# A change to a kernel

A Trainium2 kernel in Tile. Each change is traced through the code before it is run; then its result is given, and at the end why.

## The inputs

From the reference program:

~~~python
D_MODEL = 1024
BATCH = 1
SEQ = 256
DEPTH = 1
GRID_W = 64
CTX_LEN = 256
N_HEADS_M = 4
HEAD_DIM_M = 128
W_M = N_HEADS_M * HEAD_DIM_M
N_HEADS_H = 4
HEAD_DIM_H = 128
W_H = N_HEADS_H * HEAD_DIM_H
CONV_K = 3
CHUNK_M = 64
CHUNK_H = 32
N_EXPERTS = 32
TOP_K = 4
D_EXPERT = D_MODEL
SWIGLU_LIMIT = 7.0
SWIGLU_ALPHA = 1.702
MOE_BLOCK = 256
EPS = 1e-6
SPLIT_SIZES = (2 * W_M, W_M, W_M, W_H, W_H, W_H, 2 * W_H, D_MODEL, D_MODEL, 4 * N_HEADS_M)
SPLIT_POINTS = tuple(np.cumsum(SPLIT_SIZES)[:-1].tolist())
N_IN = int(sum(SPLIT_SIZES))
kernel_name = 'hybrid_mlstm_hgrn2_moe_dit'
_drawn_inputs = setup_inputs
def setup_inputs(seed: int = 0) -> dict:
    key = jax.random.key(seed)
    ks = jax.random.split(key, 32)
    nrm = jax.random.normal
    D, F, E, H = D_MODEL, D_EXPERT, N_EXPERTS, N_HEADS_M
    i_bias = 0.1 * nrm(ks[10], (DEPTH, 2, H))
    f_bias = 3.0 + 3.0 * jax.random.uniform(ks[11], (DEPTH, 2, H))
    b_in = jnp.concatenate([0.02 * nrm(ks[12], (DEPTH, N_IN - 4 * H)),
                            jnp.concatenate([i_bias, f_bias], axis=1).reshape(DEPTH, 4 * H)], axis=-1)
    return {
        'x': nrm(ks[0], (BATCH, SEQ, D)),
        'c': nrm(ks[1], (BATCH, D)),
        'ctx': nrm(ks[2], (BATCH, CTX_LEN, D)),
        'c_ctx': nrm(ks[3], (D,)),
        'w_ada': 0.5 * D ** -0.5 * nrm(ks[4], (DEPTH, D, 6 * D)),
        'b_ada': 0.02 * nrm(ks[5], (DEPTH, 6 * D)),
        'norm_mix_pre': 1.0 + 0.05 * nrm(ks[6], (DEPTH, D)),
        'norm_mix_post': 1.0 + 0.05 * nrm(ks[7], (DEPTH, D)),
        'norm_ffn_pre': 1.0 + 0.05 * nrm(ks[8], (DEPTH, D)),
        'norm_ffn_post': 1.0 + 0.05 * nrm(ks[9], (DEPTH, D)),
        'w_in': D ** -0.5 * nrm(ks[13], (DEPTH, D, N_IN)),
        'b_in': b_in,
        'conv_w': (CONV_K * CONV_K) ** -0.5 * nrm(ks[14], (DEPTH, CONV_K, CONV_K, 2 * W_M)),
        'lb_raw': 0.1 * nrm(ks[15], (DEPTH + 1, 2, W_H)),
        'm_norm': 1.0 + 0.05 * nrm(ks[16], (DEPTH, W_M)),
        'h_norm': 1.0 + 0.05 * nrm(ks[17], (DEPTH, W_H)),
        'w_pa': W_M ** -0.5 * nrm(ks[18], (DEPTH, W_M, D)),
        'w_pb': W_H ** -0.5 * nrm(ks[19], (DEPTH, W_H, D)),
        'w_out': D ** -0.5 * nrm(ks[20], (DEPTH, D, D)),
        'w_router': D ** -0.5 * nrm(ks[21], (DEPTH, D, E)),
        'b_router': 0.01 * nrm(ks[22], (DEPTH, E)),
        'w_gu': D ** -0.5 * nrm(ks[23], (DEPTH, E, D, 2 * F)),
        'b_gu': 0.02 * nrm(ks[24], (DEPTH, E, 2 * F)),
        'w_dn': F ** -0.5 * nrm(ks[25], (DEPTH, E, F, D)),
        'b_dn': 0.02 * nrm(ks[26], (DEPTH, E, D)),
    }
def setup_inputs(seed=0):
    import zlib
    import numpy as np
    out = dict(_drawn_inputs(seed))
    spreads = {}
    factors = {'norm_ffn_post': 3.786, 'lb_raw': 8.0, 'b_router': 4.083, 'b_gu': 8.0, 'b_dn': 8.0}
    for name, (base, spread) in spreads.items():
        noise = np.random.default_rng([zlib.crc32(name.encode()), seed]).standard_normal(out[name].shape)
        drawn = base * np.exp(spread * noise) if base else spread * noise
        out[name] = __import__('jax').numpy.asarray(drawn.astype(out[name].dtype))
    for name, factor in factors.items():
        out[name] = (out[name] * factor).astype(out[name].dtype)
    return out
~~~

## The kernel

This version passes the check below. Parts that the changes do not touch are left out, as marked.

~~~python
from contextlib import ExitStack
import concourse.bass as bass
import concourse.tile as tile
from concourse import mybir
from concourse._compat import with_exitstack
F32 = mybir.dt.float32
F32R = mybir.dt.float32r
BF = mybir.dt.bfloat16
I32 = mybir.dt.int32
U32 = mybir.dt.uint32
AF = mybir.ActivationFunctionType
OP = mybir.AluOpType
AX = mybir.AxisListType
PSUM = bass.MemoryType.PSUM
P = 128
D = 1024
KB = 8
T = 256
NTOK = 512
HM = 4
E = 32
CAP = 64
# ... lines 23 to 44 left out
        same = s // (2 * b) == t // (2 * b)
# ... lines 46 to 54 left out
def layer_kernel(ctx: ExitStack, tc, x, ctxt, w_ada, b_ada, n_mix_post, n_ffn_post, w_in, b_in, w_pa, w_pb, w_out,
                 w_router, b_router, w_gu, b_gu, w_dn, b_dn, consts, vecs, out, dbg=None):
# ... lines 57 to 60 left out
    w_gu, b_gu, w_dn, b_dn = w_gu[0], b_gu[0], w_dn[0], b_dn[0]
    def show(name, ap):
        if dbg is not None and name in dbg:
            nc.gpsimd.dma_start(dbg[name], ap)
    def pool(name, space=None, stack=ctx):
        kw = {} if space is None else {"space": space}
        return stack.enter_context(tc.tile_pool(name=name, bufs=1, reuse_waits="tile", **kw))
# ... lines 68 to 75 left out
    iot = cp.tile([P, CAP], F32, name="iot")
# ... lines 77 to 82 left out
    bgu = cp.tile([P, 512], F32, name="bgu")
# ... lines 84 to 91 left out
    g2n = keep.tile([P, D], F32, name="g2n")
    xr = keep.tile([P, 4 * D], F32, name="xr")
    x1, h2 = (xr[:, i * 2 * D:(i + 1) * 2 * D].rearrange("p (c d) -> p c d", c=2) for i in range(2))
    hmh = keep.tile([P, 4 * 512], F32, name="hmh")
    h_m, h_h = (hmh[:, i * D:(i + 1) * D].rearrange("p (c f) -> p c f", c=2) for i in range(2))
# ... lines 97 to 99 left out
    psm = pst.enter_context(tc.tile_pool(name="psm", bufs=1, space=PSUM, side="right", reuse_waits="tile"))
# ... lines 101 to 144 left out
    mrow = bgu
    def ada_cols(i):
        t = sp.tile([P, KB, 512], F32, name="aw", tag="aw", bufs=2)
        for h in range(2):
            nc.sync.dma_start(t[:, :, 256 * h:256 * h + 256], w_ada[:, D * h + 256 * i:D * h + 256 * i + 256]
# ... lines 150 to 161 left out
    def ada_load(c0, k):
        w = raw_tile()
        nc.sync.dma_start(w, w_ada[k * P:(k + 1) * P, c0:c0 + 2048])
        return w
    def ada_mm(bank, w, k):
        for j in range(4):
            nc.tensor.matmul(bank[32 * j:32 * j + 32, :], cs[:, k, :], w[:, 512 * j:512 * j + 512],
                             start=(k == 0), stop=(k == KB - 1), skip_group_check=True)
    banks = []
    def mm_bank():
        banks.append("mm" if len(banks) % 3 < 2 or ada_runs else "am")
        return pmm.tile([P, 512], F32, name="mm", tag=banks[-1], bufs=2 if banks[-1] == "mm" else 1)
    def half(w_, k0, nk, c0, n):
        def load(w=None):
            w = raw_tile() if w is None else w
            nc.sync.dma_start(w.rearrange("p (k f) -> p k f", f=n),
                              w_[k0 * P:(k0 + nk) * P, c0:c0 + n].rearrange("(k p) f -> p k f", p=P))
# ... lines 179 to 214 left out
    def rstd_begin(dst, src, n):
# ... lines 216 to 218 left out
        nc.scalar.activation(dst, src, AF.Ln, bias=eps, scale=1.0 / n)
# ... lines 220 to 242 left out
    def normalised(toks, r):
        sl = ss[:, 2 * r:2 * r + 2]
        with after(sqs[-2:]):
            ex = rstd_of(sl, sl, D)
# ... lines 247 to 260 left out
    def modulate(r, ks=range(KB)):
# ... lines 262 to 266 left out
        for g, pair in enumerate(pairs):
            for k in pair:
                nc.vector.tensor_scalar(xh[:, k, sl], xs[:, k], scc[:, r, k:k + 1], shc[:, r, k:k + 1], op0=OP.mult,
                                        op1=OP.add)
                last_xs[:] = [nc.scalar.activation(xs[:, k], xs[:, k], AF.Identity, scale=scc[:, r, k:k + 1],
                                                   bias=shc[:, r, k:k + 1])]
# ... lines 273 to 275 left out
    def win(c0):
        return half(w_in, 0, KB, c0, 256)
# ... lines 278 to 286 left out
    def ada_a(i):
        bank = psm.tile([P, 512], F32, name="ada", tag="O", bufs=1)
        for s in range(2):
            for j in range(4):
                nc.tensor.matmul(bank[32 * j:32 * j + 32, :], cs[:, 2 * j + s, :], ada_w[i][:, 2 * j + s],
                                 start=(s == 0), stop=(s == 1), skip_group_check=True)
        nc.vector.tensor_copy(mrow, bank)
    def ada_b(i, between=lambda: None):
# ... lines 295 to 299 left out
        col = lambda c0: cols[:, c0 + 2 * i:c0 + 2 * i + 2][:, None, :].to_broadcast([P, 2, 2])
# ... lines 301 to 306 left out
    def first_mm(u, i):
        for k in (2 * i, 2 * i + 1):
            for j in range(2):
                cs_ = slice(j * P, (j + 1) * P)
                for n, (a, b) in enumerate(((0, 0), (0, 1), (1, 0))):
                    nc.tensor.matmul(fb[u][:, j * T:(j + 1) * T], fw[u][1 + a][:, k, cs_], (xh, xl)[b][:, k, 0:T],
                                     start=(k + j + n == 0), stop=(k == KB - 1 and n == 2), skip_group_check=True)
# ... lines 314 to 321 left out
    with tc.manual_schedule():
# ... lines 323 to 330 left out
        ctmp = xr[:, 0:3 * D].rearrange("p (c d) -> p c d", c=3)
# ... lines 332 to 403 left out
    def ev_hq(j):
        def ev(b):
            nc.scalar.activation(hqT[:, j], b[:, 0:T], AF.Identity, bias=bi(HQ + j * P))
# ... lines 407 to 414 left out
    def ev_hf(r):
        def ev(b):
            if r % 4 < 2:
                sig.append(nc.scalar.activation(lf[r], b, AF.Sigmoid, bias=bi(HF + r * P)))
                sig.append(nc.scalar.activation(kk[r], b, AF.Sigmoid, bias=nb[:, r:r + 1], scale=-1.0))
            else:
                nc.scalar.activation(lf[r], b, AF.Identity, bias=bi(HF + r * P))
        return ev
    def ev_hi(cc):
        def ev(b, i):
            nc.vector.tensor_add(hi_sb[:, 2 * i:2 * i + 2, cc * 256:(cc + 1) * 256], b.rearrange("p (c f) -> p c f", c=2),
                                 bvi[:, 1:2, cc * 256:(cc + 1) * 256].to_broadcast([P, 2, 256]))
        return ev
    def log_f(r):
        nc.scalar.activation(lf[r], lf[r], AF.Ln, scale=olb[:, r:r + 1], bias=lb[:, r:r + 1])
# ... lines 430 to 440 left out
    def hgrn_head(h):
# ... lines 442 to 446 left out
        G = hq_.tile([P, 2, T], F32, name="G", tag="G_", bufs=1)
        nc.gpsimd.memset(G[:, 0, T - 1:T], 0.0)
        nc.gpsimd.memset(G[:, 1, 0:1], 0.0)
        one = cons1[:, 0:T - 1]
        nc.vector.tensor_tensor_scan(G[:, 0, 0:T - 1][:, ::-1], one, lf[rl[0]][:, T + 1:NTOK][:, ::-1], 0.0, OP.mult, OP.add)
        nc.vector.tensor_tensor_scan(G[:, 1, 1:T], one, lf[rl[1]][:, T:NTOK - 1], 0.0, OP.mult, OP.add)
        hexp.append(nc.scalar.activation(G, G, AF.Exp))
        for d in range(2):
            nc.gpsimd.tensor_tensor(G[:, d], G[:, d], kk[rl[d]][:, T:NTOK], op=OP.mult)
# ... lines 456 to 461 left out
        for d in range(2):
            qh, kh = (1, 0) if d == 0 else (0, 1)
            for li, B in enumerate(LEVELS):
# ... lines 465 to 468 left out
                ref = ref.to_broadcast([P, n, B])
# ... lines 470 to 472 left out
            first, last = (0, 1) if d == 0 else (1, 0)
# ... lines 474 to 476 left out
            hexp.append(nc.scalar.activation(Y[:, d, 2], A[:, d, last * P:(last + 1) * P], AF.Exp, bias=end))
            hexp.append(nc.scalar.activation(Y[:, d, 3], A[:, d, first * P:(first + 1) * P], AF.Exp, scale=-1.0, bias=end))
            nc.gpsimd.tensor_tensor(Y[:, d, 0:2], Y[:, d, 0:2], q2, op=OP.mult)
            nc.gpsimd.tensor_tensor(Y[:, d, 2], Y[:, d, 2], q2[:, last], op=OP.mult)
# ... lines 481 to 493 left out
        for d in range(2):
            for ch in range(2):
                nc.tensor.transpose(tr[:, d, ch], G[:, d, ch * P:(ch + 1) * P], ident)
# ... lines 497 to 508 left out
        for ch in range(2):
# ... lines 510 to 521 left out
        for ch in range(2):
# ... lines 523 to 539 left out
        for ch in range(2):
# ... lines 541 to 547 left out
    def ev_conv(blk, with_ctx):
        wcol = lambda t: cols2[:, CONV + 8 * t + blk:CONV + 8 * t + blk + 1]
        def ev(b):
            im, ci = img[blk % 4], cim[blk % 2]
            nc.scalar.activation(im[:, 1:5, 1:65], b[:, 0:T].rearrange("p (r w) -> p r w", w=64), AF.Identity,
                                 bias=bi(blk * P))
            if with_ctx:
                nc.scalar.activation(ci[:, 1:257], b[:, T:NTOK], AF.Identity, bias=bi(blk * P))
# ... lines 556 to 576 left out
    def mlstm_pool():
# ... lines 578 to 580 left out
        M["one"] = one1[0:R36].to_broadcast([R36, NTOK])
# ... lines 582 to 584 left out
    def gates():
# ... lines 586 to 607 left out
        nc.scalar.activation(ga_, ga_, AF.Ln, bias=1.0)
# ... lines 609 to 620 left out
        for d in range(2):
            nc.sync.dma_start(dr[d], ga_[32 * d:32 * d + 4, T * (1 - d):T * (2 - d)])
            nc.sync.dma_start(M["nm"][:, d], bass.AP(tensor=dr.tensor, offset=dr.offset + D * d, ap=[[0, P], [1, D]])
# ... lines 624 to 630 left out
    def silu_qk():
# ... lines 632 to 635 left out
        for h in range(HM):
            for a, n, sc in ((qT[:, h], T, float(P) ** -0.5), (kT[:, h], NTOK, None)):
# ... lines 638 to 640 left out
                if sc is None:
                    nc.vector.tensor_mul(a, a, g)
                else:
                    nc.vector.scalar_tensor_tensor(a, a, sc, g, op0=OP.mult, op1=OP.mult)
# ... lines 645 to 657 left out
    def mlstm_head(h):
# ... lines 659 to 661 left out
        for ch in range(2):
            nc.tensor.matmul(sA[:, ch], kT[:, h, T + ch * P:T + (ch + 1) * P], qT[:, h], start=True, stop=True)
        for ch in range(2):
# ... lines 665 to 667 left out
        for d in range(2):
            nc.vector.tensor_tensor(nx[:, d, 0:3:2], nm[:, d].rearrange("p (c t) -> p c t", c=2),
                                    cmask[:, d:d + 1].to_broadcast([P, 2, P]), op=OP.add)
            nc.vector.tensor_copy(nx[:, d, 1], nm[:, d, (1 - d) * P:(2 - d) * P])
        yield
        W = []
        for d in range(2):
            wt = mp.tile([P, 7, P], F32, name="wt", tag=f"wt{d}", bufs=1)
            for ch in range(2):
                exps.append(nc.scalar.activation(wt[:, 2 * ch:2 * ch + 2], nm[:, d].rearrange("p (c t) -> p c t", c=2),
                                                 AF.Exp, bias=g_col(d, 0, True, ch, h)))
            lo, hi = ((4, 6), (6, 7)) if d == 0 else ((4, 5), (5, 7))
            for ch, (a, z) in enumerate((lo, hi)):
                exps.append(nc.scalar.activation(wt[:, a:z], nx[:, d, a - 4:z - 4], AF.Exp, bias=g_col(d, 0, False, ch, h)))
# ... lines 682 to 689 left out
            W.append(wt)
        yield
        for tch in range(2):
            o = psm.tile([P, 2, P + 1], F32, name="mo_", tag="O", bufs=1)
            for d in range(2):
                wt = W[d]
# ... lines 696 to 715 left out
    def late_pool():
# ... lines 717 to 723 left out
        L["ga"], L["gb"] = (xr[:, i * 2 * D:(i + 1) * 2 * D].rearrange("p (k t) -> p k t", t=T) for i in range(2))
        L["g1n"] = lp.tile([P, D], F32, name="g1n")
# ... lines 726 to 740 left out
    def router_columns():
        t = psm.tile([P, 4, P], F32, name="s2t", tag="tr", bufs=1)
        ji = lambda a: a.rearrange("p (j i) -> p j i", j=2)
        for hf, rows_, dst in ((0, slice(64, 128, 32), s2c), (1, slice(0, 64, 32), a2c)):
            for i in range(4):
                nc.tensor.transpose(t[:, i], block_of(ada_sb[:, hf], i), ident)
            nc.vector.tensor_copy(ji(dst), t[:, :, rows_].rearrange("p i j -> p j i"))
        nc.vector.scalar_tensor_tensor(a2c, a2c, 1.0, cols[:, N_FFN:N_FFN + KB], op0=OP.add, op1=OP.mult)
        b = psm.tile([P, E], F32, name="sbp", tag="tr", bufs=1)
        for k in range(KB):
            nc.tensor.matmul(b, s2c[:, k:k + 1].to_broadcast([P, P]), wr_sb[:, k], start=(k == 0), stop=(k == KB - 1))
        nc.vector.tensor_add(br_sb, br_sb, b)
        nc.vector.tensor_tensor(wr_sb, wr_sb, a2c[:, :, None].to_broadcast([P, KB, E]), op=OP.mult)
    def ada_rows():
# ... lines 755 to 758 left out
        for i, dst, vec in ((0, L["g1n"], n_mix_post[0]), (3, g2n, n_ffn_post[0])):
            nc.sync.dma_start(dst, bass.AP(tensor=dr.tensor, offset=dr.offset + 1024 * i, ap=[[0, P], [1, D]]))
            nrm = M["mp"].tile([P, D], F32, name="nrm", tag="wt1")
            nc.sync.dma_start(nrm, bcast_rows(vec, D))
            nc.vector.tensor_mul(dst, dst, nrm)
    def ev_gate(n, c0, blk):
        def ev(b):
            nc.scalar.activation(L[n][:, blk], b[:, 0:T], AF.Identity, bias=bi(c0 + blk * P))
        return ev
    units = []
    def unit(load, run, before=None, after_=None):
# ... lines 770 to 839 left out
    for c0, n, cnt_ in ((HG, "hg", 2), (MO, "mo", 2), (GA, "ga", 4), (GB, "gb", 4)):
        for cc in range(cnt_):
            unit(win(c0 + 256 * cc), blocks_T(T, ev_gate(n, c0, 2 * cc), ev_gate(n, c0, 2 * cc + 1)),
# ... lines 843 to 848 left out
    def small_loads():
# ... lines 850 to 855 left out
        for dst, c0 in ((tri, C_TRI), (idb, C_ID), (iot, C_IOT), (ecol, C_ROW)):
            nc.gpsimd.tensor_copy(dst, tmp[:, c0:c0 + dst.shape[-1]])
        nc.sync.dma_start(wr_sb.rearrange("p (i j) e -> p i j e", j=4), w_router.rearrange("(i p j) e -> p i j e", p=P, j=4))
        nc.sync.dma_start(br_sb, bcast_rows(b_router, E))
        nc.sync.dma_start(bgu, b_gu.rearrange("e (j f) -> (e j) f", f=512))
# ... lines 861 to 881 left out
    hq_ = hg2.enter_context(tc.tile_pool(name="hq_", bufs=1, side="right", reuse_waits="tile"))
# ... lines 883 to 894 left out
    wr1 = wr2 = None
# ... lines 896 to 899 left out
    turn = [(e + E // 2) % E for e in range(E)]
    HV = 12
    HD = 3
    EH = turn[HV]
    def chunk(dtype=F32):
        n_chunk[0] += 1
        i = order[(n_chunk[0] - 1) % len(order)]
        return (wr1 if i < 3 else wr2 if i < 8 else fxh).tile([P, 4096], dtype, name="wc", tag=f"c{i}")
    def rows_of(w, e, r0, n):
        return w[e, r0:r0 + n, :] if type(e) is int else w[bass.ds(e, 1), r0:r0 + n, :].rearrange("o r f -> (o r) f")
    def load_gu(e, i, fill=True):
        t = chunk().rearrange("p (k f) -> p k f", k=2)
        rows_ = rows_of(w_gu, e, 512 * (i // 2), 512).rearrange("(p k) f -> p k f", k=4)[:, 2 * (i % 2):2 * (i % 2) + 2]
        part = lambda j, n=1: nc.sync.dma_start(t[:, j:j + n], rows_[:, j:j + n])
        if fill:
            part(0, 2)
        return t if fill else (t, part)
    def load_dn(e, i, n=4, blocks=False):
        t = chunk().rearrange("p (k f) -> p k f", k=4)
        rows_ = rows_of(w_dn, e, 512 * i, 512).rearrange("(k p) f -> p k f" if blocks else "(p k) f -> p k f", k=4)
        for j in range(0, 4, n):
            nc.sync.dma_start(t[:, j:j + n], rows_[:, j:j + n])
# ... lines 922 to 925 left out
    def first_gu(i, j):
        if len(gu_first) <= i:
            first_loads[i] = load_gu(turn[0], i, False)
# ... lines 929 to 940 left out
                (21, 1): ((first_merge, 0),),
                (22, 0): ((first_gu, 2, 1),),
                (22, 1): ((first_merge, 1),)}
    for i, u in enumerate(units[1:], 1):
        ada_runs[:] = [0] if (i, 0) in rest_at or (i, 1) in rest_at else []
        if u[2]:
            u[2]()
        cur, nxt = nxt, prep(units[i + 1] if i + 1 < len(units) else (lambda: mraw[0],))
        for j, blk in enumerate(u[1](*cur)):
            blk()
            for _ in range(rest_at.get((i, j), 0)):
                next(rest)
            if len(convs) > 2 or i > 0 and convs:
                with after(mods[-1:]):
                    convs.pop(0)()
            step(2 if work and len(work) <= 2 or i > 11 else 1)
            for f, *args in load_at.get((i, j), ()):
                if not gu_first:
                    step(100)
                    M["stack"].close()
                    vps.close()
                    fps.close()
                    wr1 = pool("wr1", stack=moe)
                    rl = pool("rl", stack=moe)
                    hb0, hb2 = (rl.tile([P, 2, D], BF, name=n) for n in ("hb0", "hb2"))
                f(*args)
        if u[3]:
            u[3]()
        if i == 1:
            with after(sig[-1:] + tps[-1:]):
                bounds()
        if i == 2:
            small_loads()
    step(100)
    wout = [half(w_out, 0, KB, 256 * i, 256) for i in range(4)]
    mcur = nxt
    gga, ggb = L["ga"], L["gb"]
    aT = [(L["aT"][:, 0, i], L["aT"][:, 1, i]) for i in range(2)]
    hand = tc.manual_schedule()
    hand.__enter__()
    yh, yl = (xl.rearrange("p k t -> p (k t)")[:, i * 2 * D:(i + 1) * 2 * D].rearrange("p (k t) -> p k t", t=T)
              for i in range(2))
    wo = [None] * 4
    def split_out(q_, hl_, eng, w):
        nc.scalar.copy(hl_[0], w)
        eng.tensor_tensor(hl_[1], w, hl_[0].bitcast(F32), op=OP.subtract)
# ... lines 987 to 997 stand in the diff
        for blk in blks:
            low_part(blk)
    def load_out(q_, t):
        nc.sync.dma_start(t.rearrange("p (k f) -> p k f", k=KB),
                          w_out[:, 256 * q_:256 * q_ + 256].rearrange("(k p) f -> p k f", p=P))
    for n_ in range(4):
        q_, i = divmod(n_, 2)
        if n_ < 3:
            mnxt = prep(((lambda: mraw[1], merges[2], lambda: hmh)[n_],))
        else:
            split_out(0, split_tiles(), nc.vector, w0)
        if n_ == 0:
            for j in range(2):
                nc.scalar.activation(ggb[:, 4 * j:4 * j + 4], ggb[:, 4 * j:4 * j + 4], AF.Sigmoid)
            nc.scalar.preload_act_table_set("natural_log_exp_and_others")
        elif n_ == 1:
            merges[3](hmh)
        elif n_ == 2:
            w0 = wout[0]()
            load_out(2, L["moh"].rearrange("p a k t -> p (a k t)"))
            load_part(0)
            w1 = wout[1]()
            load_part(1)
            load_out(3, hmh)
            parts_of(blks)
        wh_, wl_ = [a.rearrange("p (k f) -> p k f", k=HM) for a in mcur]
        g = (gga, ggb)[i]
        blks = [slice(4 * q_ + 2 * j2, 4 * q_ + 2 * j2 + 2) for j2 in range(2)]
        for j2, blk in enumerate(blks):
            b = mm_bank()
            for j in range(2):
                cs_ = slice((2 * j2 + j) * P, (2 * j2 + j + 1) * P)
                mm3(b[:, j * T:(j + 1) * T], [(wh_[:, k, cs_], wl_[:, k, cs_]) for k in range(HM)],
                    [(aT[i][0][:, k], aT[i][1][:, k]) for k in range(HM)], 0)
            nc.vector.tensor_mul(g[:, blk], b.rearrange("p (j t) -> p j t", t=T), g[:, blk])
            if i:
                nc.vector.tensor_add(gga[:, blk], gga[:, blk], ggb[:, blk])
        mcur = mnxt
    parts_of(blks)
    split_out(1, split_tiles(), nc.vector, w1)
    nc.sync.dma_start(x1, x.rearrange("(t p) d -> p t d", p=P))
    a = L["aT"].rearrange("p i a k t -> p (i a k t)")
    split_out(2, [a[:, 0:2048], a[:, 2048:4096]], nc.vector, L["moh"].rearrange("p a k t -> p (a k t)"))
    split_out(3, split_tiles(), nc.gpsimd, hmh)
    halves_ = [slice(512 * hf, 512 * hf + 512) for hf in range(2)]
    ybuf = L["moh"].rearrange("p a k t -> p (a k t)").rearrange("p (c d) -> p c d", c=2)
# ... lines 1044 to 1049 left out
    def terms(ch, q_, part, ks):
# ... lines 1051 to 1054 left out
        for k in ks:
            nc.tensor.matmul(b[:, (q_ % 2) * 256:(q_ % 2) * 256 + 256], (yh, yl)[l][:, k, toks_[ch]], wo[q_][r][:, k],
                             start=(part == 0 and k == 0), stop=(part == 2 and k == KB - 1), skip_group_check=True)
    def leave(ch, hf, between=lambda: None):
# ... lines 1059 to 1063 left out
    def first_norm(ch):
        r1 = yss[:, ch:ch + 1]
        nc.vector.tensor_add(r1, ys2[:, ch, 0:1], ys2[:, ch, 1:2])
        return rstd_begin(r1, r1, D)
# ... lines 1068 to 1070 left out
    def second_norm(ch):
        r2 = yss[:, 2 + ch:3 + ch]
        nc.vector.tensor_add(r2, xs2[:, ch, 0:1], xs2[:, ch, 1:2])
        return rstd_begin(r2, r2, D)
# ... lines 1075 to 1078 left out
        for ch in range(2):
            terms(ch, 0, part, six)
    for ch in range(2):
# ... lines 1082 to 1084 left out
        for ch in range(2):
# ... lines 1086 to 1093 left out
        for part in range(3):
            terms(1, q_, part, range(KB))
    end1()
    for hf in range(2):
        residual(0, hf)
        squares(0, hf)
    end2 = second_norm(0)
    xT = [[hmh[:, g * 512:(g + 1) * 512].rearrange("p (k t) -> p k t", t=P) for g in range(2)] for ch in range(2)]
    trT = ada_sb[:, 1, 0:2 * P]
    lsum = ada_sb[:, 1, 256:320].rearrange("p (c e) -> p c e", c=2)
    lg = rl.tile([P, 2, E], F32, name="lg")
    top = rl.tile([P, 2, 8], F32, name="top")
    idx = rl.tile([P, 2, 8], U32, name="idx")
    idf = rl.tile([P, 2, 8], F32, name="idf")
    mbf = rl.tile([P, 2, E], BF, name="mbf")
    R = rl.tile([P, 2, E], F32, name="R")
    cnt = rl.tile([P, E], I32, name="cnt")
    cmax = rl.tile([P, 1], I32, name="cmax")
    eq = hmh[:, 1792:2048].rearrange("p (c j e) -> p c j e", c=2, j=4)
    oh0 = hmh[:, 1024:1088].bitcast(BF).rearrange("p (c s) -> p c s", c=2)
    hb = [hb0, hb1, hb2]
    big = hmh[:, 1152:1216].rearrange("p (c e) -> p c e", c=2)
    lgs = [None, None]
    def turned(ch, g):
        tr = psm.tile([P, 4, P], F32, name="trr", tag="A", bufs=2)
        for k in range(4):
            nc.tensor.transpose(tr[:, k], block_of(x1[:, ch], 4 * g + k), ident)
        return tr
    def logits(ch):
        lT = psm.tile([P, P], F32, name="lT", tag="O", bufs=1)
        for g in range(2):
            for k in range(4):
                nc.tensor.matmul(lT[32 * k:32 * k + 32], wr_sb[:, 4 * g + k], xT[ch][g][:, k], start=(g == 0),
                                 stop=(g == 1), skip_group_check=True)
        return lT
    def logits_back(ch, lT):
        l_sb = trT[:, ch * P:(ch + 1) * P]
        nc.scalar.copy(l_sb, lT)
        lgs[ch] = psm.tile([P, 4, E], F32, name="lgs", tag="tr", bufs=1)
        nc.tensor.transpose(lgs[ch].rearrange("p k e -> p (k e)"), l_sb, ident)
    def select(ch):
        nc.vector.tensor_reduce(lsum[:, ch], lgs[ch].rearrange("p k e -> p e k"), AX.X, OP.add)
        nc.vector.scalar_tensor_tensor(lg[:, ch], lsum[:, ch], yss[:, 2 + ch:3 + ch], br_sb, op0=OP.mult, op1=OP.add)
        nc.vector.max(top[:, ch], lg[:, ch])
        nc.vector.max_index(idx[:, ch], top[:, ch], lg[:, ch])
        nc.vector.tensor_copy(idf[:, ch], idx[:, ch])
        nc.vector.tensor_tensor(eq[:, ch], ecol[:, None, :].to_broadcast([P, 4, E]),
# ... lines 1141 to 1158 stand in the diff
        nc.vector.tensor_scalar(oh0[:, ch], iot, R[:, ch, turn[0]:turn[0] + 1], None, op0=OP.is_equal)
    paired = lambda a, ch, hf: a[:, ch, halves_[hf]].rearrange("p (q j) -> p j q", j=4)
    blocks4 = lambda a, ch, hf: a[:, ch, halves_[hf]].rearrange("p (j q) -> p j q", j=4)
    def part(i, ch, hf, eng=nc.scalar):
        d, h, x_, r2 = blocks4(hb[i], ch, hf), paired(h2, ch, hf), paired(x1, ch, hf), yss[:, 2 + ch:3 + ch]
        if i == 2:
            eng.tensor_tensor(d, h, blocks4(hb1, ch, hf), op=OP.subtract)
        elif i == 1:
            nc.scalar.copy(d, h)
        else:
            nc.scalar.activation(d, x_, AF.Identity, scale=r2)
    def rest(ch, hf, eng):
        h, x_, r2, h0 = paired(h2, ch, hf), paired(x1, ch, hf), yss[:, 2 + ch:3 + ch], blocks4(hb0, ch, hf)
        if eng is nc.vector:
            eng.scalar_tensor_tensor(h, x_, r2, h0, op0=OP.mult, op1=OP.subtract)
        else:
            eng.tensor_scalar(h, x_, r2, None, op0=OP.mult)
            eng.tensor_tensor(h, h, h0, op=OP.subtract)
    def first_tokens(ch):
        for i in range(3):
            for k in range(KB):
                nc.tensor.matmul(xp[:, k], hb[i][:, ch, k * P:(k + 1) * P], oh0[:, ch],
                                 start=(ch == 0 and i == 0 and k == 0), stop=(ch == 1 and i == 2), skip_group_check=True)
    def modulated(xg, xp):
        for k in range(KB):
            nc.scalar.activation(xg[:, k], xp[:, k], AF.Identity, scale=a2c[:, k:k + 1], bias=s2c[:, k:k + 1])
    t00, t01 = turned(0, 0), turned(0, 1)
    end2()
    end1 = leave(1, 1, lambda: first_norm(1))
    pmm_.close()
    pb = pool("pb", PSUM, moe)
    nc.scalar.copy(xT[0][0], t00)
    nc.scalar.copy(xT[0][1], t01)
    part(0, 0, 0)
    rest(0, 0, nc.gpsimd)
    lT = logits(0)
    end1()
    residual(1, 0)
    squares(1, 0)
    t10 = turned(1, 0)
    logits_back(0, lT)
    residual(1, 1)
    squares(1, 1)
    t11 = turned(1, 1)
    nc.vector.tensor_copy(xT[1][0], t10)
    end2 = second_norm(1)
    nc.scalar.copy(xT[1][1], t11)
# ... lines 1206 to 1212 left out
    xp = px.tile([P, KB, CAP], F32, name="xp", tag="xp")
    nc.tensor.matmul(rk[:, 0], tri, mbf[:, 0], start=True, stop=True)
    banks = biases(turn[0], sel=ident)
# ... lines 1216 to 1234 left out
    for ch in range(2):
        nc.vector.tensor_scalar(oh1[:, ch], iot, R[:, ch, turn[1]:turn[1] + 1], None, op0=OP.is_equal)
# ... lines 1237 to 1239 left out
    for ch in range(2):
# ... lines 1241 to 1247 left out
    rt = mo = rpool("rt", moe)
# ... lines 1249 to 1262 left out
    early = slice(turn[0], turn[0] + HD)
# ... lines 1264 to 1274 left out
    def exchanged(dst, src):
        nc.vector.tensor_tensor(t2, src, mk[:, None, :].to_broadcast([P, 2, E]), op=OP.mult)
        nc.vector.tensor_reduce(mf, t2, AX.X, OP.add)
        nc.vector.tensor_tensor(t2, src, nk[:, None, :].to_broadcast([P, 2, E]), op=OP.mult)
        for ch in range(2):
            nc.vector.scalar_tensor_tensor(dst[:, ch, 0:E], mk, src[:, ch, EH:EH + 1], t2[:, ch], op0=OP.mult, op1=OP.add)
        nc.vector.tensor_copy(dst[:, :, EH], mf)
        nc.vector.tensor_scalar(dst[:, :, E], mf, -float(CAP) if dst is Rv else 0.0, None, op0=OP.add)
    exchanged(Rv, R)
    nc.vector.tensor_scalar(mk64, mk, float(CAP), float(CAP), op0=OP.mult, op1=OP.add)
# ... lines 1285 to 1288 left out
    for ch in range(2):
# ... lines 1290 to 1292 left out
    m4 = mk[:, :, None].to_broadcast([P, E, 4])
    nc.vector.tensor_tensor(t4, id4, m4, op=OP.mult)
    nc.vector.tensor_reduce(im, t4.rearrange("p e j -> p j e"), AX.X, OP.add)
    nc.vector.tensor_tensor(pk4, id4, nk[:, :, None].to_broadcast([P, E, 4]), op=OP.mult)
    nc.vector.tensor_tensor(t4, id4[:, EH:EH + 1].to_broadcast([P, E, 4]), m4, op=OP.mult)
# ... lines 1298 to 1300 left out
    for ch in range(2):
        nc.scalar.activation(tw[:, ch], top[:, ch, 0:4], AF.Exp, bias=tsm[:, ch:ch + 1])
    nc.vector.tensor_reduce(tsm, tw, AX.X, OP.add)
    nc.vector.reciprocal(tsm, tsm)
    for ch in range(2):
        nc.vector.tensor_scalar(tw[:, ch], tw[:, ch], tsm[:, ch:ch + 1], None, op0=OP.mult)
    nc.vector.tensor_tensor(eq, eq, tw[:, :, :, None].to_broadcast(shape), op=OP.mult)
# ... lines 1308 to 1312 left out
    pm = moe.enter_context(tc.tile_pool(name="pm", bufs=1, space=PSUM, side="right", reuse_waits="tile"))
# ... lines 1314 to 1316 left out
    def weights_T():
        wtp = pm.tile([P, T], F32, name="wtp", tag="sc", bufs=2)
        for ch in range(2):
            nc.tensor.transpose(wtp[:, ch * P:(ch + 1) * P], wT4[:, ch].rearrange("p j e -> p (j e)"), ident)
        nc.vector.tensor_copy(wT, wtp)
    def bias_mm(q_, bank):
        b = bank.rearrange("p (c f) -> p c f", c=2)
        ps_ = slice(32 * q_, 32 * q_ + 32)
        for ch in range(2):
# ... lines 1326 to 1330 left out
    def load_gus(e, last=False):
        gu = []
        while len(gu) < 4:
            t, part_ = load_gu(e, len(gu), False)
            if last:
# ... lines 1336 to 1339 left out
            gu.append(t)
        return gu
    def load_dns(e, last=False):
        return [load_dn(e, i, 1 if last and i else 4) for i in range(2)]
    def selection(col, n=CAP, R=Rv):
        oh = mo.tile([P, 2, n], BF, name="oh", tag="oh", bufs=2)
        for ch in range(2):
            nc.vector.tensor_scalar(oh[:, ch], iot[:, 0:n], R[:, ch, col:col + 1], None, op0=OP.is_equal)
        return oh
    def gather(oh, n=CAP, at=0):
        xp = px.tile([P, KB, n], F32, name="xp", tag="xp")
        for k in range(KB):
            i = 0
            for ch in range(2):
                for part in hb:
                    nc.tensor.matmul(xp[:, k], part[:, ch, k * P:(k + 1) * P], oh[:, ch], start=(i == 0), stop=(i == 5))
                    i += 1
        if n < CAP:
            xg = scr[3][:, 0:KB * n].rearrange("p (k c) -> p k c", k=KB)
        else:
            xg = hm4[at % 2].rearrange("p (k c) -> p k c", k=KB)
        modulated(xg, xp)
        return xg
    def slots(oh, n=CAP):
        op_ = pm.tile([P, T], BF, name="op_", tag="ot")
        for ch in range(2):
            for g in range(P // n):
                nc.tensor.transpose(op_[n * g:n * g + n, ch * P:(ch + 1) * P], oh[:, ch], idb)
        ohT = mo.tile([P, T], F32R, name="ohT", tag=f"ohT{n}", bufs=2 if n == CAP else 1)
        nc.vector.tensor_copy(ohT, op_)
        return ohT
    def products(banks, gu, xg, ks, n=CAP):
        G = P // n
        W = D // G
        for k in ks:
            rows_ = gu[k // 2][k % 2] if type(gu[k // 2]) is list else gu[k // 2][:, k % 2]
            for u in range(2):
                for g in range(G):
                    c0 = D * u + W * g
                    nc.tensor.matmul(banks[u][n * g:n * g + n, :], xg[:, k], rows_[:, c0:c0 + W],
                                     start=False, stop=(k == KB - 1), skip_group_check=True)
    def gated(banks, n=CAP, last=False):
        W = D * n // P
        g, u, s = [a[:, 0:W] for a in scr[0:3]]
        cut = (lambda a, i: a.rearrange("p (q j) -> p q j", j=4)[:, :, 2 * i:2 * i + 2]) if last else lambda a, i: a
        for i in range(1 + last):
            g_, s_ = cut(g, i), cut(s, i)
            nc.vector.tensor_scalar(g_, cut(banks[0], i), 7.0, None, op0=OP.min)
            nc.scalar.activation(s_, g_, AF.Sigmoid, scale=1.702)
        for i in range(1 + last):
            g_, u_, s_ = cut(g, i), cut(u, i), cut(s, i)
            nc.vector.tensor_scalar(u_, cut(banks[1], i), 7.0, -7.0, op0=OP.min, op1=OP.max)
            nc.vector.scalar_tensor_tensor(u_, u_, 1.0, g_, op0=OP.add, op1=OP.mult)
            nc.vector.tensor_mul(u_, u_, s_)
        return u
    def act_steps(u, n=CAP, parts=2):
        G = P // n
        J = KB // G
        aT_ = hm4[2][:, 0:J * P].rearrange("p (j g c) -> p j g c", j=J, g=G)
        tp = pm.tile([P, J, G, n], F32, name="tpa", tag="tpa")
        for i in range(parts):
            js = range(i * J // parts, (i + 1) * J // parts)
            for j in js:
                u_ = u[:, j::4] if n == CAP else u[:, j * P:(j + 1) * P]
                nc.tensor.transpose(tp[:, j].rearrange("p g c -> p (g c)"), u_, ident)
            js = slice(js[0], js[-1] + 1)
            nc.scalar.activation(aT_[:, js], tp[:, js], AF.Identity)
            yield aT_
    def act_T(u, n=CAP):
        return next(act_steps(u, n, 1))
    ys = [mo.tile([P, 512], F32R, name=f"ys{i}") for i in range(2)]
    def two_parts(b):
        nc.scalar.copy(ys[0], b)
        nc.vector.tensor_sub(ys[1], b, ys[0].bitcast(F32))
    def down(dn, aT_, tag="dn"):
        b = pb.tile([P, 512], F32, name="dnl", tag=tag)
        for g in range(2):
            for j in range(4):
                for hf in range(2):
                    nc.tensor.matmul(b[64 * hf:64 * hf + 64, :], aT_[:, j, g], dn[g][:, j, hf * 512:hf * 512 + 512],
                                     start=(g == 0 and j == 0), stop=(g == 1 and j == 3), skip_group_check=True)
        return b
    def scatter(col, ohT, ch, first=False):
        s = [pm.tile([P, 512], F32, name="sc", tag="sc", bufs=2) for hf in range(2)]
        for i in range(2):
            for hf in range(2):
                ps_ = slice(64 * hf, 64 * hf + 64)
                nc.tensor.matmul(s[hf], ohT[ps_, ch * P:(ch + 1) * P], ys[i][ps_], start=(i == 0), stop=(i == 1))
        for hf in range(2):
            dst = acc[:, ch, hf * 512:hf * 512 + 512]
            if first:
                nc.vector.tensor_scalar(dst, s[hf], wv[:, ch, col:col + 1], None, op0=OP.mult)
            else:
                nc.vector.scalar_tensor_tensor(dst, s[hf], wv[:, ch, col:col + 1], dst, op0=OP.mult, op1=OP.add)
    def more_slots(e, gu, dn, first):
        n = 32
        if first:
            nc.vector.tensor_scalar(R[:, :, e], R[:, :, e], -float(first), None, op0=OP.add)
        oh = selection(e, n, R)
        xg, ohT = gather(oh, n), slots(oh, n)
        banks = biases(e, n, ident)
        products(banks, gu, xg, range(KB), n)
        aT_ = act_T(gated(banks, n), n)
        for hf in range(2):
            b = pb.tile([P, 512], F32, name="dn", tag="dn")
            for j in range(2):
                for g in range(4):
                    i = 2 * g + j
                    nc.tensor.matmul(b[n * g:n * g + n, :], aT_[:, j, g], dn[i // 4][:, i % 4, hf * 512:hf * 512 + 512],
                                     start=(j == 0), stop=(j == 1), skip_group_check=True)
            two_parts(b)
            for ch in range(2):
                s = pm.tile([P, 512], F32, name="sc", tag="sc", bufs=2)
                for i in range(2):
                    nc.tensor.matmul(s, ohT[:, ch * P:(ch + 1) * P], ys[i], start=(i == 0), stop=(i == 1))
                dst = acc[:, ch, hf * 512:hf * 512 + 512]
                nc.vector.scalar_tensor_tensor(dst, s, wsel[:, ch, e:e + 1], dst, op0=OP.mult, op1=OP.add)
    def scatter_last(e, b, ohT, ys):
        estack.append(exp_table([nc.scalar.copy(ys[0], b)]))
        nc.vector.tensor_sub(ys[1], b, ys[0].bitcast(F32))
        for ch in range(2):
            for hf in range(2):
                ps_ = slice(64 * hf, 64 * hf + 64)
                p_, t = ((pm, "sc"), (pm, "sc"), (pb, "pu"), (pb, "dn"))[2 * ch + hf]
                s = p_.tile([P, 512], F32, name="sc", tag=t, bufs=1 + (t == "sc"))
                for i in range(2):
                    nc.tensor.matmul(s, ohT[ps_, ch * P:(ch + 1) * P], ys[i][ps_], start=(i == 0), stop=(i == 1))
                dst = acc[:, ch, hf * 512:hf * 512 + 512]
                nc.vector.scalar_tensor_tensor(dst, s, wv[:, ch, e:e + 1], dst, op0=OP.mult, op1=OP.add)
                nc.scalar.activation(s, dst, AF.Square, accum_out=yss[:, 2 * ch + hf:2 * ch + hf + 1])
                if ch == 0:
                    nc.gpsimd.tensor_tensor(scr[hf], dst, g2n[:, hf * 512:hf * 512 + 512], op=OP.mult)
        for hf in range(2):
            hs_ = slice(512 * hf, 512 * hf + 512)
            nc.vector.scalar_tensor_tensor(scr[2 + hf], acc[:, 1, hs_], 1.0, g2n[:, hs_], op0=OP.mult, op1=OP.mult)
    def count(src, engines=mybir.ALL_ENGINES):
# ... lines 1476 to 1483 stand in the diff
            first_dn.append(load_dn(turn[0], len(first_dn)))
        else:
            nc.sync.dma_start(gu_first[3][what], w_gu[turn[0], 514 + what:1024:4, :])
    loaded = [(gu_first, first_dn), (gu_second, load_dns(turn[1]))]
    visits = [(e, e) for e in turn]
    visits.insert(HV + 1, (EH, E))
    NV = len(visits)
    prev = None
    xgs, ohs, ohTs = {0: xg}, {1: oh1}, {0: ohT}
    for n, (e, col) in enumerate(visits):
        final = n == NV - 1
        if n >= 2 and col < E:
            number = e if n < HD else nc.values_load(emi[0:1, e:e + 1], engines=[mybir.EngineType.SP], min_val=0, max_val=E - 1)
            loaded.append((load_gus(number, final), load_dns(number, final)))
        elif n >= 2:
            loaded.append(loaded[-1])
        gu, dn = loaded[n]
        if final:
            most = nc.values_load(cmax[0:1, 0:1], min_val=-2 * CAP, max_val=T)
        if n == NE:
            nc.gpsimd.tensor_copy(wT4, wsel.unsqueeze(2).to_broadcast([P, 2, 4, E]))
            for q_ in range(4):
# ... lines 1506 to 1534 stand in the diff
                pass
            for q_ in range(2):
                sum_bias(2 + q_, spare[q_])
            y = down(dn, aT_, "pg")
            break
        if n + 2 < NV:
            xgs[n + 2] = gather(ohs[n + 2], at=n + 2)
        prev = (col, dn, u)
    hand.__exit__(None, None, None)
    y_slot = chunk(F32R)
    ys_last = [y_slot[:, i * 512:i * 512 + 512] for i in range(2)]
    order = [order[n % NR] for n in range(6 * E, 6 * E + NR - 3)]
    with tc.If(most > 0):
        for e in turn:
            with tc.If(nc.values_load(cnt[0:1, e:e + 1], min_val=0, max_val=T) > 0):
                gu, dn = [load_gu(e, i) for i in range(4)], [load_dn(e, i, blocks=True) for i in range(2)]
                for i in range((T - CAP) // 32):
                    more_slots(e, gu, dn, 32 if i else 0)
    scatter_last(turn[-1], y, ohTs[NV - 1], ys_last)
    with tc.manual_schedule():
        ends = []
        for ch in range(2):
            r = yss[:, 4 + ch:5 + ch]
            nc.vector.tensor_add(r, yss[:, 2 * ch:2 * ch + 1], yss[:, 2 * ch + 1:2 * ch + 2])
            ends.append(rstd_begin(r, r, D))
        for ch in range(2):
            ends[ch]()
            for hf in range(2):
                hs_ = slice(512 * hf, 512 * hf + 512)
                nc.vector.scalar_tensor_tensor(x1[:, ch, hs_], scr[2 * ch + hf], yss[:, 4 + ch:5 + ch], x1[:, ch, hs_],
                                               op0=OP.mult, op1=OP.add)
                nc.sync.dma_start(out[ch * P:(ch + 1) * P, hs_], x1[:, ch, hs_])
    estack.pop().close()
    moe.close()
_INS = ["x", "ctx", "w_ada", "b_ada", "norm_mix_post", "norm_ffn_post", "w_in", "b_in", "w_pa", "w_pb", "w_out", "w_router",
        "b_router", "w_gu", "b_gu", "w_dn", "b_dn"]
_OUTS = [((1, 256, 1024), "float32")]
def _arrays(inputs):
    import numpy as np
    a = {n: np.ascontiguousarray(inputs[n]) for n in _INS}
    a["consts"] = _constants()
    rows = lambda *ns: np.concatenate([np.asarray(inputs[n]).reshape(-1)[:MG if n == "b_in" else None].reshape(-1, P) for n in ns])
    v = np.zeros((P, 3 * P + 2), np.float32)
    v[:108, 0:P] = rows("b_ada", "norm_mix_pre", "b_in")
    v[108:116, 0:P] = np.asarray(inputs["norm_ffn_pre"]).reshape(2, P, 4).transpose(0, 2, 1).reshape(8, P)
    v[:112, P:2 * P] = rows("conv_w", "lb_raw", "m_norm", "h_norm", "c", "c_ctx")
# ... lines 1581 to 1586 left out
def kernel(**inputs):
# ... lines 1588 to 1593 left out
    arrays, args = {}, []
    for name, a in _arrays(inputs).items():
        arrays[f"in_{name}_dram"] = a
        args.append(nc.dram_tensor(f"in_{name}_dram", a.shape, _mybir.dt.from_np(a.dtype), kind="ExternalInput").ap())
    for i, (shape, dtype) in enumerate(_OUTS):
        dt = _mybir.dt.from_np(_np.dtype(dtype))
        args.append(nc.dram_tensor(f"out_{i}_dram", shape, dt, kind="ExternalOutput").ap())
    with _tile.TileContext(nc) as tc:
        layer_kernel(tc, *args)
    r = _run(nc, [arrays], core_ids=[0])
    return r.results[0]["out_0_dram"]
~~~

## The check

Each version is built for the chip and then run in the instruction-level simulator with its race detector on. The run must end, and the outputs must be finite and agree with the reference within bounds. A version can fail by a data race, a semaphore race, a deadlock, NaN or inf, wrong values, a read of memory that it has not written, or a refusal by the build. The simulator fills memory that was never written with NaN and refuses most reads of bytes that still belong to an earlier tile. Tile gives a tile its slot at its first write; tiles of one tag take their slots in the order in which the code first writes them, while other ready work may be reordered; a deadlock over slots is found when the kernel is built. The race detector takes semaphore waits and drains, with what follows from them, as order. Queue order serves between TensorE's matmuls and transposes, except in the row-tile case below; on another engine it does not order a compute instruction's write after an earlier compute instruction's read, whatever the distance. It also counts as data races, when nothing orders them, two engines on one PSUM bank and 32-partition quadrant, reads included; two matmuls from different row tiles of one tiling mode into one bank and quadrant; and two Pool instructions in which different Q7 cores both read or both write the same 16 partitions, the cores being counted from each operand's start partition. A wait on an engine's compute instruction covers its earlier compute instructions. Most reads of SBUF or PSUM bytes last written under another tensor's name are refused, padding included.

## Change 1, to the kernel above

~~~diff
--- before.py
+++ after.py
@@ -987,11 +987,8 @@
         wo[q_] = [a.rearrange("p (k f) -> p k f", k=KB) for a in hl_]
     def low_part(blk):
         nc.vector.tensor_sub(yl[:, blk], gga[:, blk], yh[:, blk].bitcast(F32))
-    t = chunk().rearrange("p (k f) -> p k f", k=4)
-    first_dn = [t]
-    def load_part(j, t=t):
-        rows_ = rows_of(w_dn, turn[0], 0, 512).rearrange("(p k) f -> p k f", k=4)
-        nc.sync.dma_start(t[:, 2 * j:2 * j + 2], rows_[:, 2 * j:2 * j + 2])
+    t, load_part = load_gu(turn[1], 0, False)
+    gu_second = [t]
     def parts_of(blks):
         for blk in blks:
             nc.scalar.copy(yh[:, blk], gga[:, blk])
@@ -1141,18 +1138,19 @@
                                 idf[:, ch, 0:4, None].to_broadcast([P, 4, E]), op=OP.is_equal)
         with nc.allow_low_precision("sums of at most one 1"):
             nc.vector.tensor_reduce(mbf[:, ch], eq[:, ch].rearrange("p j e -> p e j"), AX.X, OP.add)
-    def biases(e, n=CAP, sel=None):
+    def bias(u, e, n=CAP, sel=None):
         G = P // n
         W = D // G
-        banks = [p_.tile([P, 512], F32, name=t, tag=t, bufs=1 + (t == "sc"))[:, 0:W]
-                 for p_, t in (((pb, "pg"), (pb, "pu")) if n == CAP else ((pb, "dn"), (pm, "sc")))]
+        p_, t = (((pb, "pg"), (pb, "pu")) if n == CAP else ((pb, "dn"), (pm, "sc")))[u]
+        bank = p_.tile([P, 512], F32, name=t, tag=t, bufs=1 + (t == "sc"))[:, 0:W]
         sel = pk if sel is None else sel
-        for u in range(2):
-            for g in range(G):
-                j, c0 = divmod(D * u + W * g, 512)
-                nc.tensor.matmul(banks[u][n * g:n * g + n, :], sel[:, 4 * e + j:4 * e + j + 1].to_broadcast([P, n]),
-                                 bgu[:, c0:c0 + W], start=True, stop=False, skip_group_check=True)
-        return banks
+        for g in range(G):
+            j, c0 = divmod(D * u + W * g, 512)
+            nc.tensor.matmul(bank[n * g:n * g + n, :], sel[:, 4 * e + j:4 * e + j + 1].to_broadcast([P, n]),
+                             bgu[:, c0:c0 + W], start=True, stop=False, skip_group_check=True)
+        return bank
+    def biases(*args, **kw):
+        return [bias(u, *args, **kw) for u in range(2)]
     def token_slots(ch):
         nc.vector.tensor_scalar(big[:, ch], mbf[:, ch], -BIG, BIG, op0=OP.mult, op1=OP.add)
         nc.vector.tensor_add(R[:, ch], rk[:, ch], big[:, ch])
@@ -1476,8 +1474,8 @@
         return nc.values_load(src, engines=engines, min_val=0, max_val=T + CAP)
     ohT = slots(oh0)
     gu_first.append([scr_, xr[:, 2 * D:4 * D]])
-    gu_second = []
-    for what in ("down", "second", 0, "second", "second", 1, "second"):
+    first_dn = []
+    for what in ("second", "second", 0, "second", "down", "down", 1):
         if what == "second":
             gu_second.append(load_gu(turn[1], len(gu_second)))
         elif what == "down":
@@ -1506,29 +1504,41 @@
                 nc.gpsimd.dma_start(bdn[32 * q_:32 * q_ + 32], b_dn[:, 256 * q_:256 * q_ + 256])
         if prev:
             pcol, pdn, pu = prev
+            banks = [bias(0, e)]
             aT_ = act_T(pu)
-            banks = biases(e)
+            banks.append(bias(1, e))
             if n == NV - 5:
                 weights_T()
             if NV - 4 <= n < NV - 2:
                 sum_bias(n % 2, bias_mm(n % 2, pm.tile([P, 512], F32, name="b", tag="sc", bufs=2)))
+            if n > 1:
+                two_parts(down(pdn, aT_))
+        if n + 2 < NV and n < 2:
+            ohs[n + 2] = selection(visits[n + 2][1])
+        if n > 1:
+            products(banks, gu, xgs[n], range(0, 2))
+            scatter(pcol, ohTs[n - 1], 0)
+            if n + 2 < NV:
+                ohs[n + 2] = selection(visits[n + 2][1])
+            products(banks, gu, xgs[n], range(2, 3))
+            scatter(pcol, ohTs[n - 1], 1)
+            if n < NV - 1:
+                ohTs[n + 1] = slots(ohs[n + 1])
+            products(banks, gu, xgs[n], range(3, KB))
+        else:
+            products(banks, gu, xgs[n], range(0, 4))
+            if n == 0:
+                xgs[1] = gather(ohs[1], at=1)
+            else:
+                ohTs[n + 1] = slots(ohs[n + 1])
+            products(banks, gu, xgs[n], range(4, KB))
+            if n == 0:
+                ohTs[1] = slots(ohs[1])
+        u = gated(banks, last=final)
+        if n == 1:
             two_parts(down(pdn, aT_))
-        products(banks, gu, xgs[n], range(0, 2))
-        if prev:
-            scatter(pcol, ohTs[n - 1], 0, n == 1)
-        if n + 2 < NV:
-            ohs[n + 2] = selection(visits[n + 2][1])
-        products(banks, gu, xgs[n], range(2, 3))
-        if prev:
-            scatter(pcol, ohTs[n - 1], 1, n == 1)
-        if n == 0:
-            xgs[1] = gather(ohs[1], at=1)
-        if 0 < n < NV - 1:
-            ohTs[n + 1] = slots(ohs[n + 1])
-        products(banks, gu, xgs[n], range(3, KB))
-        if n == 0:
-            ohTs[1] = slots(ohs[1])
-        u = gated(banks, last=final)
+            for ch in range(2):
+                scatter(pcol, ohTs[0], ch, True)
         if final:
             spare = [bias_mm(2 + q_, p_.tile([P, 512], F32, name="b", tag=t)) for q_, (p_, t) in enumerate(((px, "xp"), (pb, "dn")))]
             for aT_ in act_steps(u):
~~~

### Trace

1. The diff, hunk by hunk.
- Hunk 1 (line 987): the early "wc" chunk held expert `turn[0]`'s first down weights. It now holds `turn[1]`'s first gate/up piece, from `load_gu(turn[1], 0, False)`, and starts `gu_second`.
- Hunk 2 (line 1141): `biases` is split into `bias(u, ...)`, one bank each, tags "pg"/"pu" or "dn"/"sc", with `biases` as a wrapper.
- Hunk 3 (line 1476): `first_dn` now starts empty, and the load order becomes second, second, 0, second, down, down, 1.
- Hunk 4 (line 1506): inside `for n, (e, col)`, the bias of bank 1 follows `act_T`. For n = 1 the down product, `two_parts` and both scatters move behind `gated`. `slots` for n = 1 now comes before those scatters. Tags touched include "oh" (2), "ohT64" (2), "ot", "sc", "dn", "tpa", "pg", "pu", and the tiles `ys`, `scr`, `acc`.

2. Hunk 1, coverage. `load_gu(..., False)` returns `(t, part)` with `part = lambda j, n=1: nc.sync.dma_start(t[:, j:j + n], rows_[:, j:j + n])`, where `t` is [P, 2, 2048]. The calls `load_part(0)` and `load_part(1)` write t[:, 0] and t[:, 1], which is the whole tile. With i = 0 the rows are 0:512, k 0:2. `products` reads `gu[k // 2][:, k % 2]` for k = 0, 1 from this piece. The data match, and both writes precede the reads at n = 1.

3. Hunk 3, counts. `gu_second` has 1 piece and gains 3 "second" entries, giving 4, and `len(gu_second)` gives i = 1, 2, 3. `first_dn` gains two "down" entries, i = 0 and 1. The old list had one early down, one "down" and four "second". Both versions take 6 chunks here, so the later chunk positions do not move. `load_dns(turn[1])` takes two more. At n = 2 the new loads replace tiles whose reads at n = 0 and n = 1 are already issued, and the two `turn[1]` down chunks keep their old positions. The entries 0 and 1 still load `gu_first[3]`. The new chunk placement raises no cycle in the printed lines.

4. Hunk 2, shapes. For n = CAP, G = 2 and W = 512, so `divmod(D * u + W * g, 512)` gives j = 0, 1 for u = 0 and j = 2, 3 for u = 1. These are the same operands and `start=True` flags as before, on the 64-row halves of one bank each. For n = 32, G = 4 and W = 256, and the bank is cut `[:, 0:W]`. In the loop `bias(0, e)` takes "pg" and `bias(1, e)` takes "pu". The previous banks were read by the previous `gated`, which is already issued. This closes.

5. Hunk 4, n = 0. `prev` is None and `banks` comes from the earlier `biases(turn[0], sel=ident)`. `ohs[2] = selection(...)` runs, then products 0 to 3, `xgs[1] = gather(ohs[1], at=1)`, products 4 to 7, and `ohTs[1] = slots(ohs[1])`. After `gated`, `n + 2 < NV` gives `xgs[2]`. Every k is covered once, and `xgs[1]` exists before n = 1.

6. "ohT64" by hand. `slots` ends with `ohT = mo.tile([P, T], F32R, name="ohT", tag=f"ohT{n}", bufs=2 if n == CAP else 1)`, then `nc.vector.tensor_copy(ohT, op_)`. All these calls use n = CAP, so the tag is "ohT64" with two slots.
- First write: `ohT = slots(oh0)`, stored as `ohTs[0]`, slot A.
- Second write: at n = 0, `ohTs[1]`, slot B.
- Third write: at n = 1, in the `else` branch, `ohTs[n + 1] = slots(ohs[n + 1])`, which is `ohTs[2]`. It needs slot A or B.
The question is whether either slot is finished by then.

7. Readers. `ohTs[0]` is read in the new tail of n = 1: `scatter(pcol, ohTs[0], ch, True)`, for ch = 0 and 1, whose matmuls take `ohT[ps_, ch * P:(ch + 1) * P]`. That tail stands after `slots(ohs[2])`, products 4 to 7, `gated` and `two_parts(down(pdn, aT_))`. `ohTs[1]` is read at n = 2 by `scatter(pcol, ohTs[n - 1], 0)`, later still. At the third write both slots therefore hold tiles with reads to come, so three tiles are live over two slots. The old text placed both scatters of n = 1 before `slots`, which freed A for the third write.

8. Could anything run the scatter first? The block lies within `hand = tc.manual_schedule()`, which is left only at `hand.__exit__` after the loop, so the written order stands. The engines confirm the cycle. The VectorE queue holds the `tensor_copy` into `ohTs[2]`, then the `gated` operations, then `nc.vector.tensor_sub(ys[1], b, ...)`. The copy must wait for the release of `ohTs[0]`, which needs the scatter matmuls. Those matmuls read `ys[i][ps_]` for i = 1, which the later `tensor_sub` writes. Under `tc.manual_schedule()` VectorE keeps the written order, so the `tensor_sub` cannot pass the waiting copy. The wait closes on itself: copy, scatter, `tensor_sub`, copy. The n = 0 and n = 1 visits are Python constants, so this occurs on every schedule.

9. The "oh" tag, for comparison. `selection` writes `ohs[2]` at n = 0, `ohs[3]` at n = 1 and `ohs[4]` at n = 2. The slot of `ohs[2]` is last read by the gather at n = 0 and by `slots(ohs[2])` at n = 1, both before the write at n = 2. `ohs[1]` is `oh1` from outside `selection`. This tag closes.

10. Later trips. At a middle trip such as n = 5, `two_parts`, the scatter of ch 0, selection, and the scatter of ch 1 with `ohTs[4]` all precede `slots(ohs[6])`. The live set there is `ohTs[5]` plus the new tile, two of two. At n = NV - 1 `slots` and selection are skipped by their guards, products cover 0:2, 2:3 and 3:8, and the tail breaks after `y`. `ohTs[NV - 1]` was made at n = NV - 2. These trips are sound, and only n = 1 departs.

11. Data of the n = 1 tail. `aT_` is formed by `act_T(pu)` before `gated` rewrites `scr[1]`, so `u` is not lost. `down` takes tag "dn", free at that point. `scatter(..., True)` is the first write of `acc`, and n = 2 adds to it. The values would be right if the order could be executed.

12. Weighing. The chunk swap, the bias split, the `acc` start and the later trips all hold. The third "ohT64" write at n = 1 needs a slot whose reader stands behind it in written order and depends on later VectorE work. That is certain and is met while the kernel is built. The forecast is a deadlock over tile slots, before any value is computed.

Verdict before the run: it deadlocks (chance of passing: 3 in 100).

### Result

The version deadlocked.

~~~text
DeadlockException: Deadlock detected!
Tile ohT_4803 (needed by I-4804, InstTensorCopy from kernel.py::1367) is waiting for a slot of tag 'ohT64' of pool 'rt' (bufs=2); all of that tag's slots are held by ohT_4588, ohT_4703.
Tile wc_5093 (needed by I-5094, InstDMACopy from kernel.py::913) is waiting for a slot of tag 'c0' of pool 'wr1' (bufs=1); all of that tag's slots are held by wc_4602.
If the tiles on a line above must be live at the same time, raise bufs= for their tag or give some of them another tag.
  line 1611, in kernel: with _tile.TileContext(nc) as tc:
~~~

## Trying a fix

Steps 6 to 8 found it: `ohT_4803`, needed by I-4804, is `ohTs[2]`; `ohT_4588` and `ohT_4703` are `ohTs[0]` and `ohTs[1]`. The `wc_5093` line likely follows, `wc_4602` awaiting blocked reads. Moving that `slots` call behind both scatters needs no third buffer.

~~~diff
--- before.py
+++ after.py
@@ -1530,6 +1530,4 @@
             if n == 0:
                 xgs[1] = gather(ohs[1], at=1)
-            else:
-                ohTs[n + 1] = slots(ohs[n + 1])
             products(banks, gu, xgs[n], range(4, KB))
             if n == 0:
@@ -1540,4 +1538,5 @@
             for ch in range(2):
                 scatter(pcol, ohTs[0], ch, True)
+            ohTs[2] = slots(ohs[2])
         if final:
             spare = [bias_mm(2 + q_, p_.tile([P, 512], F32, name="b", tag=t)) for q_, (p_, t) in enumerate(((px, "xp"), (pb, "dn")))]
~~~

The third "ohT64" write now follows both reads of `ohTs[0]`, so two slots suffice. `ohTs[2]` is first read at n = 3, and `ohs[2]` still gets its last read before n = 2 reuses its "oh" slot. No tile or byte is added. The remaining risk is that `wc_5093` waits on a cycle of its own through the unprinted `order`, or that the moved tail hides a second fault; both look small. Chance of passing: 88 in 100.

The patched version passed the check.

The run confirms that two "ohT64" slots suffice once `slots(ohs[2])` follows both scatters of `ohTs[0]`. The 'c0' wait is gone as well, with the chunk placement unchanged, as the try held likely. The patch cures the fault for the check; the patched version was not run on a chip. It gives up only the place of that call between the two groups of products at n = 1. The printed later visits need no mending.

## Why change 1 failed

The deciding rule is that a tile beyond `bufs` can take a slot only after the last use of the tile that held it, and that under `hand = tc.manual_schedule()` this use must not depend on the waiting write or on work written behind it on its engine. The first half is shown by `bufs=2 if n == CAP else 1` and the message. The message does not name the written order; that half follows from `tc.manual_schedule()` and from the deadlock itself, since ready work could otherwise have been moved ahead. Before the change, both scatters at n = 1 stood before `slots`, which protected these lines.

On a chip. The build stops while the instructions are being ordered, so no program exists and nothing reaches a chip.

The trace in hindsight. The forecast was right: a deadlock over tile slots while the kernel is built. Steps 6 to 8 decided it and hold. Step 8 rests on the written order inside `tc.manual_schedule()`, which the result bears out; its chain through `tensor_sub` is what closes the cycle, and the message does not spell it out. Step 3 found no cycle from the chunk placement, and the message's 'c0' line does not contradict this, since the patched version keeps that placement and passes.

To carry over. When a hand-scheduled change moves a tile's last use later, or a first write of its tag earlier, list the first writes of that tag in written order and check that each one beyond `bufs` stands after the last use of the tile whose slot it takes, or else that this last use does not depend on that write or on work written behind it on the same engine.
